# A change to a kernel

A Trainium2 kernel in raw Bass. Each change is traced through the code before it is run; then its result is given, and at the end why.

## The inputs

From the reference program:

~~~python
D_MODEL = 1024
BATCH = 1
SEQ = 512
DEPTH = 2
DEC_BATCH = 8
DEC_SEQ = 1
PAST_LEN = 4096
PAGE_SIZE = 128
N_MIXERS = 2
N_RET_LAYERS = (DEPTH + N_MIXERS - 1) // N_MIXERS
N_GDN_LAYERS = DEPTH // N_MIXERS
RET_HEADS = 4
RET_DK = D_MODEL // RET_HEADS
RET_DV = 2 * RET_DK
RET_IN = 2 * RET_HEADS * RET_DK + 2 * RET_HEADS * RET_DV
RET_CHUNK = 64
ROPE_BASE = 10000.0
GDN_HEADS = 8
GDN_DK = 128
GDN_DV = 128
GDN_QKV = GDN_HEADS * (2 * GDN_DK + GDN_DV)
GDN_IN = GDN_QKV + GDN_HEADS * GDN_DV + 2 * GDN_HEADS
CONV_W = 4
GDN_CHUNK = 64
D_FF = 2816
EPS = 1e-6
kernel_name = 'retention_gdn_macaron_decode_step'
_drawn_inputs = setup_inputs
def setup_inputs(seed: int = 0) -> dict:
    key = jax.random.key(seed)
    ks = jax.random.split(key, 17)
    f32 = jnp.float32
    def nrm(k, shape, scale):
        return jax.random.normal(k, shape, f32) * scale
    x_prompt = nrm(ks[0], (BATCH, SEQ, D_MODEL), 1.0)
    x_sample = nrm(ks[1], (DEC_BATCH, DEC_SEQ, D_MODEL), 1.0)
    state_ret = nrm(ks[2], (N_RET_LAYERS, DEC_BATCH, RET_HEADS, RET_DK, RET_DV), 1.0)
    state_gdn = nrm(ks[3], (N_GDN_LAYERS, DEC_BATCH, GDN_HEADS, GDN_DK, GDN_DV), 0.5)
    state_gdn_conv = nrm(ks[4], (N_GDN_LAYERS, DEC_BATCH, CONV_W - 1, GDN_QKV), 1.0)
    norm_g = 1.0 + nrm(ks[5], (DEPTH, 3, D_MODEL), 0.05)
    ffn_gu = nrm(ks[6], (DEPTH, 2, D_MODEL, 2 * D_FF), D_MODEL ** -0.5)
    ffn_down = nrm(ks[7], (DEPTH, 2, D_FF, D_MODEL), D_FF ** -0.5)
    ret_w_in = nrm(ks[8], (N_RET_LAYERS, D_MODEL, RET_IN), D_MODEL ** -0.5)
    ret_w_out = nrm(ks[9], (N_RET_LAYERS, RET_HEADS * RET_DV, D_MODEL), (RET_HEADS * RET_DV) ** -0.5)
    gdn_w_in = nrm(ks[10], (N_GDN_LAYERS, D_MODEL, GDN_IN), D_MODEL ** -0.5)
    gdn_conv_w = nrm(ks[11], (N_GDN_LAYERS, CONV_W, GDN_QKV), CONV_W ** -0.5)
    gdn_a_log = jnp.log(jax.random.uniform(ks[12], (N_GDN_LAYERS, GDN_HEADS), f32, 1.0, 16.0))
    dt = jnp.exp(jax.random.uniform(ks[13], (N_GDN_LAYERS, GDN_HEADS), f32, math.log(1e-3), math.log(1e-1)))
    gdn_dt_bias = dt + jnp.log(-jnp.expm1(-dt))
    gdn_norm_w = 1.0 + nrm(ks[14], (N_GDN_LAYERS, GDN_DV), 0.05)
    gdn_w_out = nrm(ks[15], (N_GDN_LAYERS, GDN_HEADS * GDN_DV, D_MODEL), (GDN_HEADS * GDN_DV) ** -0.5)
    final_g = 1.0 + nrm(ks[16], (D_MODEL,), 0.05)
    return {'x_prompt': x_prompt, 'x_sample': x_sample, 'state_ret': state_ret, 'state_gdn': state_gdn,
            'state_gdn_conv': state_gdn_conv, 'norm_g': norm_g, 'ffn_gu': ffn_gu, 'ffn_down': ffn_down,
            'ret_w_in': ret_w_in, 'ret_w_out': ret_w_out, 'gdn_w_in': gdn_w_in, 'gdn_conv_w': gdn_conv_w,
            'gdn_a_log': gdn_a_log, 'gdn_dt_bias': gdn_dt_bias, 'gdn_norm_w': gdn_norm_w,
            'gdn_w_out': gdn_w_out, 'final_g': final_g}
def setup_inputs(seed=0):
    import zlib
    import numpy as np
    out = dict(_drawn_inputs(seed))
    spreads = {}
    factors = {'gdn_norm_w': 2.707}
    for name, (base, spread) in spreads.items():
        noise = np.random.default_rng([zlib.crc32(name.encode()), seed]).standard_normal(out[name].shape)
        drawn = base * np.exp(spread * noise) if base else spread * noise
        out[name] = __import__('jax').numpy.asarray(drawn.astype(out[name].dtype))
    for name, factor in factors.items():
        out[name] = (out[name] * factor).astype(out[name].dtype)
    return out
~~~

## The kernel

This version passes the check below. Parts that the changes do not touch are left out, as marked.

~~~python
from contextlib import ExitStack
import concourse.bass as bass
from concourse import mybir
F32 = mybir.dt.float32
F32R = mybir.dt.float32r
ALU = mybir.AluOpType
ACT = mybir.ActivationFunctionType
P = 128
D, SEQ, DEC = 1024, 512, 8
KT = D // P
NTOK = SEQ + DEC
HALF = NTOK // 2
# ... lines 13 to 15 left out
SLOT = 16 * P
RH, RK, RV = 4, 256, 512
RET_SCALE = RK ** -0.5
RING = 4
LOW = 32
# ... lines 21 to 26 left out
    def did(self, name):
        assert self.names[self.seen % len(self.names)] == name, (name, self.names[self.seen % len(self.names)])
        self.seen += 1
        return 1
RET_T = Steps("p0 p1 p23 k01 v0 v1 v2 k23 v3 vs o0 o1 o2 o3 s0 s1 n "
              "b0 b1 b2 b3 q0 q1 b4 b5 q2 q3 b6 b7 q4 q5 q6 q7 ns")
RET_V = Steps("q k pt0 pt1 pt23 k01 k23 vlo ro u0 u1 on0 u2 u3 y0 lo0 on1 u4 u5 y1 lo1 on2 u6 u7 y2 lo2 on3 "
              "os ossq rs osn ys2 yh2 yl2 y3 ys yh lo3 yl")
RET_A = Steps("v0 v1 v2 v3 vs o0 sq0 o1 sq1 o2 sq2 o3 sq3 s0 s1 root "
# ... lines 36 to 39 left out
GH, GG, GC, LV = 8, 4, 4, 6
GDN_SLOTS, GDN_UNITS = 10, 24
GDN_SLOT_DONE = [0, 2, 4, 6, 8, 10, 12, 14, 16, 20, 24]
TAPS = 4
U_LEN = TAPS - 1 + SEQ + TAPS * DEC
C_LEN = U_LEN - (TAPS - 1)
# ... lines 46 to 59 stand in the diff
                        out += [f"os{GC * p + b}" for b in early[l]]
# ... lines 61 to 68 stand in the diff
PRE_T = Steps("cw ba tb bcol blast smp")
PRE_V = Steps("wg cw pk bf ba y m d di z w p0 p1 p2 p3 p4 p5 p6 l r sp a bcol cdl kd beb sma smb eab")
# ... lines 71 to 73 left out
SPREAD_AFTER = {12: [0], 13: [1, 2, 3], 14: [4, 5, 6, 7]}
GDN_T = Steps(" ".join([
# ... lines 76 to 93 stand in the diff
    def __init__(self, kind, slots, units, cols, norm, index):
        self.per_slot, self.per_unit = max(slots, units) // slots, max(slots, units) // units
        self.kind, self.slots, self.units, self.cols, self.norm, self.index = kind, slots, units, cols, norm, index
# ... lines 97 to 100 left out
def plan():
# ... lines 102 to 113 left out
    slot, unit, part = 0, KT, KT
    for n, ph in enumerate(phases):
        ph.slot0, ph.unit0, ph.part0 = slot, unit, part
        slot, unit = slot + ph.slots, unit + ph.units
        part += max(ph.slots, ph.units)
        ph.next_cols = phases[n + 1].cols if n + 1 < len(phases) else 0
# ... lines 120 to 130 left out
def build(nc, a, outs):
    with ExitStack() as ctx:
        def sb(name, shape, dt=F32, stack=ctx):
            return stack.enter_context(nc.sbuf_tensor(name, shape, dt))
# ... lines 135 to 140 left out
        wh = sb("wh", [P, 2, SLOT], F32R)
        wl = sb("wl", [P, 2, SLOT], F32R)
# ... lines 143 to 146 left out
        eps = sb("eps", [P, 1])
        ssq = sb("ssq", [P, NTOK])
        sq = sb("sq", [P, 2, NTOK])
        rinv = sb("rinv", [P, NTOK])
        ps = ctx.enter_context(nc.psum_tensor("ps", [P, 8, 512], F32))
        def pair(u):
            return ps[:, 2 * (u % 2):2 * (u % 2) + 2, 0:HALF]
        def halves(ap):
            return ap.rearrange("p (h t) -> p h t", h=2)
        w_landed = [sem("w_landed0"), sem("w_landed1")]
        w_high = sem("w_high")
        w_low = sem("w_low")
        parts_done = sem("parts_done")
        acc_free = sem("acc_free")
# ... lines 161 to 187 left out
        gdn_t, gdn_v, gdn_a, gdn_p = sem("gdn_t"), sem("gdn_v"), sem("gdn_a"), sem("gdn_p")
# ... lines 189 to 193 left out
        eps_set = sem("eps_set")
        rst_zero = sem("rst_zero")
# ... lines 196 to 206 left out
            return t[:].rearrange("p h n -> p (h n)")
        def gather(n):
# ... lines 209 to 214 stand in the diff
            xin = sb("xin", [P, 4, D], stack=st)
# ... lines 216 to 243 left out
        with ExitStack() as st:
            with ExitStack() as sc:
# ... lines 246 to 249 left out
                norm_w = sb("norm_w", [P, 1], stack=sc)
# ... lines 251 to 254 left out
            with ExitStack() as sc:
                sb("ffn_below", [P, FFN_WORDS], stack=sc)
                wba = sb("wba", [P, KT, 2 * GH], stack=sc)
# ... lines 258 to 263 stand in the diff
            gs = sb("gs", [P, GG, P], stack=st)
# ... lines 265 to 285 left out
            with ExitStack() as sc:
                names = "d1 d2 eb kb kd vb m mt t1 la lb u".split()
# ... lines 288 to 299 stand in the diff
        levels = [gcon[:, (3 + n) * P:(4 + n) * P] for n in range(7)]
# ... lines 301 to 380 left out
        def _(pool):
# ... lines 382 to 449 left out
            def gdn_body(ph, g):
                T, V, A, Q = GDN_T, GDN_V, GDN_A, GDN_P
# ... lines 452 to 462 left out
                pool.wait_ge(gdn_a, A("cse2", g))
# ... lines 464 to 466 left out
                    pool.dma_start(cols(outs[7][0, b]), c_out[4 + 4 * b:7 + 4 * b]).then_inc(c_stored, 16)
# ... lines 468 to 473 stand in the diff
                            pool.wait_ge(c_stored, 144 * (g + 1))
                        add(ch["d1"][:], ch["dd"][:], every(biglo), ALU.add).then_inc(gdn_p, Q.did(f"n1.{c}"))
                    for l in range(1, LV + 1):
                        for c, ch in both:
                            if l < 3:
                                pool.wait_ge(gdn_v, V(f"m0.{c}" if l == 2 else f"L.{c}", g))
                            if l > 2:
                                pool.wait_ge(gdn_t, T(f"t{l - 2}.{c}", g))
                            add(ch["lb" if l % 2 else "la"][:], ch["d1"][:], every(levels[l]), ALU.mult).then_inc(gdn_p, Q.did(f"l{l}.{c}"))
                        if l in (2, 4):
                            for b in range(GC * p + l - 2, GC * p + l):
                                pool.wait_ge(g_landed[b % RING], 32 * g + 16 * p + 16)
                                pool.wait_ge(gdn_t, T(f"r{p}", g))
                                mine = g_ring[:, b % RING]
                                add(mine, mine, heads(eab[:, 0, h0:h0 + GG, b]), ALU.mult).then_inc(gdn_p, Q.did(f"se{b}"))
                    for c, ch in both:
                        pool.wait_ge(gdn_v, V("s0" if c == 0 else f"S.{c - 1}", g))
                        add(gs2[:], gs[:], heads(cdrep[:, c, h0:h0 + GG]), ALU.mult).then_inc(gdn_p, Q.did(f"s2.{c}"))
                    for b in range(GC * p, GC * p + GC):
                        pool.wait_ge(gdn_v, V(f"sn{b}", g))
                        pool.dma_start(state(outs[6], b), g_ring[:, b % RING]).then_inc(g_stored[b % RING], 16)
                    if p == 0:
                        for b in range(RING):
# ... lines 497 to 504 stand in the diff
                if ph.kind == "gdn":
# ... lines 506 to 528 left out
        def _(pe):
# ... lines 530 to 542 left out
            def products(q, s, n_tiles, col0, step, high, low, kt0, first, last_):
                for t in range(n_tiles):
                    c = col0 + t * step
                    hi_w, lo_w = wh[:, s, c:c + P], wl[:, s, c:c + P]
                    begin, end = first and t == 0, last_ and t == n_tiles - 1
                    for w_, v, b_, e_ in ((hi_w, high, begin, False), (hi_w, low, False, False), (lo_w, high, False, end)):
                        for h in range(2):
                            m_ = nc.tensor.matmul(ps[:, 2 * q + h, 0:HALF], w_, v[:, kt0 + t, h * HALF:(h + 1) * HALF],
                                                  start=b_, stop=e_)
                return m_
# ... lines 553 to 740 left out
            def gdn_body(ph, g):
                T, V, A, Q = GDN_T, GDN_V, GDN_A, GDN_P
                h0 = g * GG
                def v(name):
                    pe.wait_ge(gdn_v, V(name, g))
                def act_(name):
                    pe.wait_ge(gdn_a, A(name, g))
                def did(m_, name):
                    m_.then_inc(gdn_t, T.did(name))
# ... lines 750 to 774 left out
                if g == 0:
# ... lines 776 to 782 stand in the diff
                def unit(n):
                    if n % 2 == 0:
                        pe.wait_ge(w_low, ph.slot0 + GDN_SLOTS * g + n // 2 + 1)
                    pe.wait_ge(acc_free, ph.unit0 + GDN_UNITS * g + n - 1)
                    in_products(n % 2, (n // 2) % 2, False, n % 2).then_inc(parts_done, 1)
                for n in range(15):
# ... lines 789 to 794 left out
                    if n in LENGTH_AFTER:
# ... lines 796 to 820 stand in the diff
                                                      gq[:, h, SEQ + b:SEQ + b + 1], start=True, stop=True)
                            did(m_, f"os{b}")
                for p in range(2):
                    both = [(2 * p + x_, 4 - 4 * x_, chain[x_]) for x_ in range(2)]
# ... lines 825 to 827 left out
                    for c, bb, ch in both:
                        at_ = slice(c * P, (c + 1) * P)
                        if p == 0 and c == 1:
                            unit(15)
                            pe.wait_ge(acc_free, ph.unit0 + GDN_UNITS * g + 16)
                        v(f"aut.{c}")
                        did(nc.tensor.matmul(ps[:, bb, :], ones[:], ch["t1"][:].rearrange("p h n -> p (h n)"), start=True, stop=True), f"br.{c}")
                        for n, src, name in ((1, gk, "kt"), (2, gv, "vt")):
# ... lines 836 to 844 stand in the diff
                        for h in range(GG):
                            m_ = nc.tensor.matmul(ps[:, bb + 1, h * P:(h + 1) * P], gk[:, h, at_], gq[:, h, at_], start=True, stop=True)
# ... lines 847 to 856 left out
                    for l in range(1, LV + 1):
                        for c, bb, ch in both:
# ... lines 859 to 861 left out
                            else:
                                v(f"a{l - 1}.{c}")
# ... lines 864 to 869 stand in the diff
                                v(f"dd.{c}")
                                act_(f"eb.{c}")
# ... lines 872 to 876 left out
                            sample_step(p, l, 1 + c % 2)
# ... lines 878 to 883 stand in the diff
                    for c, bb, ch in both:
# ... lines 885 to 890 stand in the diff
                        for h in range(GG):
                            o = ps[:, bb + 1, h * P:(h + 1) * P]
                            nc.tensor.matmul(o, gs[:, h, :], ch["eb"][:, h, :], start=True, stop=False)
# ... lines 894 to 928 stand in the diff
                    gdn_pre(ph)
# ... lines 930 to 980 left out
        def _(act):
            def split(ph, k, s, cols, done=None):
                act.wait_ge(w_landed[s], 16 * (k - s) + 32)
                if not isinstance(k, int) or k >= 2:
                    act.wait_ge(parts_done, ph.slot_done(k - 2) if done is None else done)
                nc.scalar.activation(wh[:, s, 0:cols], raw[:, s, 0:cols], ACT.Copy).then_inc(w_high, 1)
# ... lines 987 to 1069 left out
            def gdn_body(ph, g, last):
                T, V, A, Q = GDN_T, GDN_V, GDN_A, GDN_P
# ... lines 1072 to 1074 left out
                def t_(name):
                    act.wait_ge(gdn_t, T(name, g))
                def v(name):
                    act.wait_ge(gdn_v, V(name, g))
                t_("ct")
                nc.scalar.activation(c_old[:], ps[:, 6, 0:12 * 3 * DEC], ACT.Copy).then_inc(gdn_a, A.did("ctc"))
                for n in range(12):
# ... lines 1082 to 1095 left out
                    if n < 8:
                        if n == 0:
                            act.wait_ge(x_ssq, KT * ph.norm)
                        if n >= 2:
                            t_(f"ln{n - 2}")
                        act.wait_ge(gdn_a, A(f"si{n}", g))
                        nc.scalar.activation(sq[:, n % 2, :], dst[:, n % 4, :], ACT.Square).then_inc(gdn_a, A.did(f"sq{n}"))
                    if n == 9:
                        t_("ln7")
                        act.wait_ge(eps_set, 6)
                        nc.scalar.activation(halves(roots[:]), ps[0:GH, 4:6, 0:HALF], ACT.Sqrt, scale=scale_q[:, 0:1], bias=eps_q[:, 0:1])\
# ... lines 1107 to 1114 stand in the diff
                        v(f"dd.{c}")
                        copy(ch["eb"][:], bb, f"eb.{c}", ACT.Exp)
                        act.wait_ge(gdn_p, Q(f"n1.{c}", g))
                        nc.scalar.activation(ch["d1"][:], ch["d1"][:], ACT.Exp, scale=-1.0).then_inc(gdn_a, A.did(f"d1.{c}"))
                    for c, bb, ch in both:
                        v(f"n2.{c}")
# ... lines 1121 to 1126 stand in the diff
                    for l in range(1, LV + 1):
                        for c, bb, ch in both:
                            if l < LV:
# ... lines 1130 to 1132 left out
                                nc.scalar.activation(dst, none.broadcast_to([P, dst.shape[1], 2 ** l]), ACT.Copy)\
                                    .then_inc(gdn_a, A.did(f"z{l}.{c}"))
                        for c, bb, ch in both:
                            t_(f"t{l}.{c}")
                            nc.scalar.activation(blocks(flat(ch["t1"]), l, 1), blocks(ps[:, bb + 3, :], l, 1), ACT.Copy).then_inc(gdn_a, A.did(f"t{l}.{c}"))
                    for c, bb, ch in both:
                        t_(f"u.{c}")
# ... lines 1140 to 1163 stand in the diff
                    if last:
                        act.wait_ge(acc_free, ph.unit0 + GDN_UNITS * g + 16 + n + 1)
                        scaled(ph.norm, n, n % 2, False)
            for ph in phases:
# ... lines 1168 to 1192 left out
                if ph.kind == "down":
                    def body(i, last):
                        for q in range(2):
# ... lines 1196 to 1203 left out
                            nc.scalar.activation(xh[:, t, :], x[:, t, :], ACT.Copy,
                                                 scale=gains[:, bass.ds(KT * ph.norm + t, 1)]).then_inc(x_high, 1)
# ... lines 1206 to 1215 left out
        def _(dve):
            def split(ph, k, s, cols):
                dve.wait_ge(w_high, k + 1)
                nc.vector.tensor_tensor(wl[:, s, 0:cols], raw[:, s, 0:cols], wh[:, s, 0:cols].bitcast(F32),
                                        ALU.subtract).then_inc(w_low, 1)
# ... lines 1221 to 1238 left out
            def ret_body(ph, h, last):
# ... lines 1240 to 1248 left out
                V, A, T = RET_V, RET_A, RET_T
# ... lines 1250 to 1320 left out
                        nc.vector.tensor_copy(o_s[:].rearrange("p e b -> p (e b)"), ps[:, 7, 0:4 * DEC]).then_inc(ret_v, V.did("os"))
# ... lines 1322 to 1428 left out
            def gdn_body(ph, g, last):
                T, V, A, Q = GDN_T, GDN_V, GDN_A, GDN_P
# ... lines 1431 to 1434 left out
                def t_(name):
                    dve.wait_ge(gdn_t, T(name, g))
                def v(name):
                    dve.wait_ge(gdn_v, V(name, g))
                def act_(name):
                    dve.wait_ge(gdn_a, A(name, g))
                def did(m_, name):
                    m_.then_inc(gdn_v, V.did(name))
# ... lines 1443 to 1449 left out
                for n in range(12):
# ... lines 1451 to 1466 left out
                    w_ = lambda j: conv_w[:, j, (n // 4) * GH + h0 + n % 4:(n // 4) * GH + h0 + n % 4 + 1]
# ... lines 1468 to 1476 left out
                    if n == 10:
# ... lines 1478 to 1484 stand in the diff
                def gate_unit(n):
                    dve.wait_ge(parts_done, ph.part0 + GDN_UNITS * g + 12 + n + 1)
                    nc.vector.tensor_tensor(halves(gz[:, n, :]), pair(n), halves(rinv[:]), ALU.mult).then_inc(acc_free, 1)
                for n in range(3):
# ... lines 1489 to 1491 left out
                    for m in SPREAD_AFTER.get(12 + n, []):
                        t_(f"bc{m}")
                        dst = (gq, gk)[m // 4][:, m % 4, :]
                        b_ = 4 + 2 * (m % 2)
                        did(nc.vector.tensor_tensor(halves(dst), halves(dst), ps[:, b_:b_ + 2, 0:HALF], ALU.mult), f"dq{m}")
                def sample_step(p, l):
                    tt = nc.vector.tensor_tensor
                    first = GC * p
                    if l == 1:
                        t_(f"r{p}")
                        w_, at_ = wt[:, :, first:first + GC], slice(first, first + GC)
                        r_ = ps[:, 1, 0:GG * GC].rearrange("p (h b) -> p h b", h=GG)
                        did(tt(w_, r_, eab[:, 0, h0:h0 + GG, at_], ALU.mult), f"wa{p}")
                        v(f"wa{p}")
                        did(tt(w_, gv[:, :, SEQ + first:SEQ + first + GC], w_, ALU.subtract), f"wb{p}")
                        v(f"wb{p}")
                        did(tt(w_, w_, eab[:, 1, h0:h0 + GG, at_], ALU.mult), f"wc{p}")
                        v(f"wc{p}")
                    if l in (2, 4):
                        for b in range(first + l - 2, first + l):
                            t_(f"wr{b}")
                            did(tt(dg[b % 2], by_head(5 - 4 * (b % 2)), heads(gk[:, :, SEQ + b]), ALU.mult), f"kw{b}")
                            dve.wait_ge(gdn_p, Q(f"se{b}", g))
                            v(f"kw{b}")
                            did(tt(g_ring[:, b % RING], g_ring[:, b % RING], dg[b % 2], ALU.add), f"sn{b}")
                    if l in (3, 5):
                        for b in range(first + l - 3, first + l - 1):
                            t_(f"os{b}")
                            did(nc.vector.tensor_copy(gq[:, :, SEQ + b], ps[:, 5 - 4 * (b % 2), 0:GG]), f"oz{b}")
                    if l in (1, 3):
                        if l == 3:
# ... lines 1523 to 1528 stand in the diff
                    tt = nc.vector.tensor_tensor
                    hs = lambda t, c: heads(t[:, c, h0:h0 + GG])
# ... lines 1531 to 1538 left out
                    for c, bb, ch in both:
# ... lines 1540 to 1545 left out
                        did(tt(ch["kd"][:], by_head(bb + 1), hs(kdcol, c), ALU.mult), f"kd.{c}")
                        t_(f"vt.{c}")
# ... lines 1548 to 1553 stand in the diff
                        for h in range(GG):
                            m_ = nc.vector.scalar_tensor_tensor(ch["d1"][:, h, :], by_head(bb + 3)[:, h, :], small[:, 6, c, h0 + h:h0 + h + 1],
# ... lines 1556 to 1561 left out
                    for c, bb, ch in both:
# ... lines 1563 to 1565 left out
                        act_(f"eb.{c}")
                        did(tt(ch["eb"][:], gq[:, :, c * P:(c + 1) * P], ch["eb"][:], ALU.mult), f"qd.{c}")
# ... lines 1568 to 1573 stand in the diff
                            v(f"m0.{c}" if l == 1 else f"b{l - 1}.{c}")
                            mine = blocks(flat(ch["mt"]), l, 1)
                            did(tt(mine, mine, blocks(ps[:, bb, :], l, 1), ALU.subtract), f"a{l}.{c}")
                            if l < LV:
                                t_(f"b{l}.{c}")
# ... lines 1579 to 1613 stand in the diff
                        scaled_low(ph.norm, n)
# ... lines 1615 to 1736 left out
~~~

## The check

Each version is built for the chip and then run in the instruction-level simulator with its race detector on. The run must end, and the outputs must be finite and agree with the reference within bounds. A version can fail by a data race, a semaphore race, a deadlock, NaN or inf, wrong values, a read of memory that it has not written, or a refusal by the build. The simulator fills memory that was never written with NaN and refuses most reads of bytes that still belong to an earlier tile. The race detector takes semaphore waits and drains, with what follows from them, as order. Queue order serves between TensorE's matmuls and transposes, except in the row-tile case below; on another engine it does not order a compute instruction's write after an earlier compute instruction's read, whatever the distance. It also counts as data races, when nothing orders them, two engines on one PSUM bank and 32-partition quadrant, reads included; two matmuls from different row tiles of one tiling mode into one bank and quadrant; and two Pool instructions in which different Q7 cores both read or both write the same 16 partitions, the cores being counted from each operand's start partition. A wait on an engine's compute instruction covers its earlier compute instructions. Most reads of SBUF or PSUM bytes last written under another tensor's name are refused, padding included.

## Change 1, to the kernel above

~~~diff
--- before.py
+++ after.py
@@ -46,14 +46,20 @@
 TAIL = U_LEN - SEQ
 FFN_WORDS = (2 + 2 * FT) * NTOK
 GDN_WORDS = 24560
-def pairs(before, level, late, samples=None, early={}):
+def pairs(before, level, late, samples=None, early={}, norm={}):
     out = []
     for p in range(2):
         both = (2 * p, 2 * p + 1)
-        for group in before:
-            out += [f"{n}.{c}" for c in both for n in group.split()]
+        extra = lambda at_: norm.get(at_, "").split() if p else []
+        out += extra("start")
+        for i, group in enumerate(before):
+            for c in both:
+                out += [f"{n}.{c}" for n in group.split()]
+                out += extra(f"before{i}.{c}")
         for l in range(1, LV + 1):
             for group in level:
+                if group == "a b" and l == LV:
+                    out += extra("last level")
                 for c in both:
                     out += [f"{n}{l}.{c}" for n in group.split() if not (l == LV and n in ("b", "z"))]
                     if group == "a b" and l in early and c % 2 == 0:
@@ -61,8 +67,11 @@
             if samples and l in samples:
                 out += [f"{n}{p}" for n in samples[l][0].split()]
                 out += [f"{n}{GC * p + b}" for b in samples[l][1] for n in samples[l][2].split()]
+            out += extra(f"level{l}")
         for group in late:
-            out += [f"{n}.{c}" for c in both for n in group.split()]
+            for c in both:
+                for n in group.split():
+                    out += [f"{n}.{c}"] + extra(f"{n}.{c}")
     return " ".join(out)
 def each(n, *names):
     return " ".join(f"{m}{i}" for i in range(n) for m in names)
@@ -76,18 +85,22 @@
     "ct", " ".join((f"cs{TURN_AFTER[n]} " if n in TURN_AFTER else "") + (f"ln{LENGTH_AFTER[n]} " if n in LENGTH_AFTER else "")
                    + " ".join(f"bc{m}" for m in SPREAD_AFTER.get(n, [])) for n in range(16)),
     pairs(["br kt vt kk", "qk mt"], ["t", "a b"], ["u wk", "w o s"],
-          early={3: (0,), 5: (2,)}, samples={1: ("r", (), ""), 2: ("", (0, 1), "wr"), 3: ("", (1,), "os"), 4: ("", (2, 3), "wr"), 5: ("", (3,), "os")}),
-    each(4, "nn"), each(4, "nb")]))
+          early={3: (0,), 5: (2,)}, samples={1: ("r", (), ""), 2: ("", (0, 1), "wr"), 3: ("", (1,), "os"), 4: ("", (2, 3), "wr"), 5: ("", (3,), "os")},
+          norm={"before0.2": each(4, "nnA"), "last level": each(4, "nbA"), "w.2": "hu0", "s.2": "hu1", "w.3": "hu2"}),
+    "hu3 hu4", each(4, "nnB"), "hu5 hu6 hu7", each(4, "nbB")]))
 GDN_V = Steps(" ".join([
     "uz s0", each(11, "ux", "ca", "cb", "cc", "cd"), "ri rh rl ux11 ca11 cb11 cc11 cd11", each(8, "dq"),
     pairs(["aut", "dd kb kd vb n2", "L l0 m0", "pt qd"], ["a b"], ["W S"],
           {1: ("wa wb wc", (0, 1), "dg"), 2: ("", (0, 1), "kw sn"), 3: ("", (0, 1, 2, 3), "oz"), 4: ("", (2, 3), "kw sn"),
-           5: ("", (2, 3), "oz")}).replace("oz2 oz3", "dg2 dg3", 1).replace("oz6 oz7", "dg6 dg7", 1),
-    "rn rnh rnl y0 yz0 y1 yz1 lo0 y2 yz2 lo1 y3 yz3 lo2 lo3"]))
+           5: ("", (2, 3), "oz")},
+          norm={"before1.2": "ssA", "level4": "rnA", "level5": "rhA rlA", "last level": "yA0 yA1", "level6": "yzA0 yzA1 loA0 loA1",
+                "S.2": "xa0", "W.3": "xa1", "S.3": "xa2"}).replace("oz2 oz3", "dg2 dg3", 1).replace("oz6 oz7", "dg6 dg7", 1),
+    "xa3 xa4 rnB rhB rlB xa5 xa6 yB0 yzB0 yB1 yzB1 xa7 loB0 yB2 yzB2 loB1 yB3 yzB3 loB2 loB3"]))
 GDN_A = Steps(" ".join([
     "ctc", each(4, "si", "sq"), "si4 cse0 sq4 si5 sq5 si6 sq6 si7 sq7 si8 cse1 si9 rt si10 si11 cse2",
-    pairs(["eb d1", "d2", "mt"], ["z", "t"], ["u wk", "oc"]),
-    "sz", each(4, "nsq"), "nrt", each(4, "hi")]))
+    pairs(["eb d1", "d2", "mt"], ["z", "t"], ["u wk", "oc"],
+          norm={"start": each(4, "sqA"), "before1.3": "sz rtA", "wk.2": "hiA0 hiA1"}),
+    each(4, "sqB"), "rtB", each(4, "hiB")]))
 GDN_P = Steps(" ".join([
     pairs(["n1"], ["l"], ["s2"], {2: ("", (0, 1), "se"), 4: ("", (2, 3), "se")})]))
 class Phase:
@@ -209,6 +222,8 @@
             return one_col[:, GH - 1 - n:2 * GH - 1 - n]
         def spread(n):
             return gpick[:, n:n + 1].broadcast_to([LOW + GH, P])
+        def by_two(bank):
+            return ps[:, bank, :].rearrange("p (h n) -> p h n", h=2)
         def by_head(bank, n=P):
             return ps[:, bank, 0:GG * n].rearrange("p (h n) -> p h n", h=GG)
         with ExitStack() as st:
@@ -258,6 +273,9 @@
                 conv_rows = sb("conv_rows", [TAPS * 3 * GH, P], stack=sc)
                 gpick_in = sb("gpick_in", [LOW + GH, GH], stack=sc)
             gq = sb("gq", [P, GG, NTOK], stack=st)
+            with ExitStack() as sc:
+                gyh = sb("gyh", [P, GG, NTOK], F32R, stack=sc)
+                gyl = sb("gyl", [P, GG, NTOK], F32R, stack=sc)
             gk = sb("gk", [P, GG, NTOK], stack=st)
             gv = sb("gv", [P, GG, NTOK], stack=st)
             gz = sb("gz", [P, GG, NTOK], stack=st)
@@ -288,12 +306,8 @@
                 chain = [{n: sb(f"{n}_{x_}", [P, GG, P], stack=sc) for n in names} for x_ in range(2)]
                 for ch in chain:
                     ch["dd"], ch["wk"] = ch["u"], ch["lb"]
-            with ExitStack() as sc:
-                gyh = sb("gyh", [P, GG, NTOK], F32R, stack=sc)
-                gyl = sb("gyl", [P, GG, NTOK], F32R, stack=sc)
-                gsq = sb("gsq", [P, 4, NTOK], stack=sc)
-                roots_o = sb("roots_o", [GH, NTOK], stack=sc)
-                rst_o = sb("rst_o", [LOW + GH, NTOK], F32R, stack=sc)
+        gsq, roots_o, rst_o = gk, gv[0:GH, 0, :], gyl[0:LOW + GH, 1, :]
+        part = {"A": slice(0, 2 * P), "B": slice(2 * P, NTOK)}
         wt = ssq[:, 0:GG * DEC].rearrange("p (h b) -> p h b", h=GG)
         dg = [sq[:, n, 0:GG * P].rearrange("p (h n) -> p h n", h=GG) for n in range(2)]
         ut, negup, biglo = (gcon[:, n * P:(n + 1) * P] for n in range(3))
@@ -468,6 +482,9 @@
                 add = lambda o, i0, i1, op: nc.gpsimd.tensor_tensor(o, i0, i1, op)
                 for p in range(2):
                     both = [(2 * p + x_, chain[x_]) for x_ in range(2)]
+                    if p:
+                        pool.wait_ge(gdn_t, T("vt.1", g))
+                        nc.gpsimd.memset(rst_o[:, part["A"]].bitcast(F32), 0.0).then_inc(rst_zero, 1)
                     for c, ch in both:
                         pool.wait_ge(gdn_v, V(f"dd.{c}", g))
                         if p == 0:
@@ -497,8 +514,8 @@
                             pool.wait_ge(g_stored[b], 32 * g + 16)
                             pool.wait_ge(gdn_t, T(f"os{b}", g))
                             pool.dma_start(g_ring[:, b], state(a["state_gdn"], b + RING)).then_inc(g_landed[b], 16)
+                nc.gpsimd.memset(rst_o[:, part["B"]].bitcast(F32), 0.0).then_inc(rst_zero, 1)
                 pool.wait_ge(gdn_v, V("S.3", g))
-                nc.gpsimd.memset(rst_o[:].bitcast(F32), 0.0).then_inc(rst_zero, 1)
                 pool.dma_start(outs[3][0, 0, h0:h0 + GG].rearrange("h p e -> p h e"), gs[:]).then_inc(gs_stored, 16)
             sum_squares(0)
             for ph in phases:
@@ -776,7 +793,7 @@
                     pe.wait_ge(ssq_root, ph.norm)
                 pe.wait_ge(c_landed, 16 * (g + 1))
                 if g:
-                    pe.wait_ge(gdn_v, GDN_V("yz3", g - 1))
+                    pe.wait_ge(gdn_v, GDN_V("yzB3", g - 1))
                 for n in range(12):
                     m_ = nc.tensor.transpose(ps[:, 6, n * 24:(n + 1) * 24], c_in[:, n // 4, (n % 4) * P:(n % 4 + 1) * P], ident[0:24, 0:24])
                 did(m_, "ct")
@@ -796,25 +813,42 @@
                         lengths(LENGTH_AFTER[n])
                     for m in SPREAD_AFTER.get(n, []):
                         spread_out(m)
+                def out_part(n, name, t):
+                    w_ = slice((n % 4) * P + t * 4 * P, (n % 4 + 1) * P + t * 4 * P)
+                    hi_w, lo_w, at_ = wh[:, n // 4, w_], wl[:, n // 4, w_], part[name]
+                    o = ps[:, 7 - 4 * (n % 2), 0:at_.stop - at_.start]
+                    nc.tensor.matmul(o, hi_w, gyh[:, t, at_], start=t == 0, stop=False)
+                    nc.tensor.matmul(o, hi_w, gyl[:, t, at_], start=False, stop=False)
+                    return nc.tensor.matmul(o, lo_w, gyh[:, t, at_], start=False, stop=t == GG - 1)
+                def first_half(n):
+                    if n % 4 == 0:
+                        pe.wait_ge(w_low, ph.slot0 + GDN_SLOTS * g + 8 + n // 4 + 1)
+                    if n == 0:
+                        v("loA1")
+                    if n >= 2:
+                        v(f"xa{n - 2}")
+                    for t in range(GG):
+                        m_ = out_part(n, "A", t)
+                    did(m_, f"hu{n}")
                 v("dq7")
                 act_("si11")
-                def sample_step(p, l, part):
+                def sample_step(p, l, step):
                     if l == 1:
-                        if part == 0:
+                        if step == 0:
                             v("pt.1" if p == 0 else "pt.3")
-                        for b in (GC * p + part,) if part < 2 else (GC * p + 2, GC * p + 3):
+                        for b in (GC * p + step,) if step < 2 else (GC * p + 2, GC * p + 3):
                             pe.wait_ge(g_landed[b % RING], 32 * g + 16 * p + 16)
                             for h in range(GG):
                                 m_ = nc.tensor.matmul(ps[:, 1, h * GC + b % GC:h * GC + b % GC + 1], g_ring[:, b % RING, h, :],
                                                       gk[:, h, SEQ + b:SEQ + b + 1], start=True, stop=True)
-                        if part == 2:
+                        if step == 2:
                             did(m_, f"r{p}")
-                    if l in (2, 4) and part == 2:
+                    if l in (2, 4) and step == 2:
                         for b in range(GC * p + l - 2, GC * p + l):
                             v(f"dg{b}")
                             did(nc.tensor.matmul(ps[:, 5 - 4 * (b % 2), :], ones[:], sq[:, b % 2, 0:GG * P], start=True, stop=True), f"wr{b}")
-                    if l in (3, 5) and part:
-                        for b in (GC * p + l - 4 + part,):
+                    if l in (3, 5) and step:
+                        for b in (GC * p + l - 4 + step,):
                             v(f"sn{b}")
                             for h in range(GG):
                                 m_ = nc.tensor.matmul(ps[:, 5 - 4 * (b % 2), h:h + 1], g_ring[:, b % RING, h, :],
@@ -836,9 +870,16 @@
                             for h in range(GG):
                                 m_ = nc.tensor.transpose(ps[:, bb + n, h * P:(h + 1) * P], src[:, h, at_], ident[:])
                             did(m_, f"{name}.{c}")
+                        if c == 3:
+                            v("ssA")
                         for h in range(GG):
                             m_ = nc.tensor.matmul(ps[:, bb + 3, h * P:(h + 1) * P], gk[:, h, at_], gk[:, h, at_], start=True, stop=True)
                         did(m_, f"kk.{c}")
+                        if c == 2:
+                            for h in range(GG):
+                                act_(f"sqA{h}")
+                                did(nc.tensor.matmul(ps[0:GH, 3, part["A"]], gather(h), gsq[:, h, part["A"]], start=h == 0, stop=h == GG - 1),
+                                    f"nnA{h}")
                     for c, bb, ch in both:
                         at_ = slice(c * P, (c + 1) * P)
                         v(f"kd.{c}")
@@ -864,6 +905,12 @@
                                 act_(f"t{l - 1}.{c}")
                             four(bb + 3, ch["lb" if l % 2 else "la"], ch["mt"], f"t{l}.{c}")
                         sample_step(p, l, 0)
+                        if p and l == LV:
+                            v("oz7")
+                            v("rlA")
+                            for h in range(GG):
+                                did(nc.tensor.matmul(ps[:, 5 - 4 * (h // 2), (h % 2) * 2 * P:(h % 2 + 1) * 2 * P], spread(h), rst_o[:, part["A"]],
+                                                     start=True, stop=True), f"nbA{h}")
                         for c, bb, ch in both:
                             act_(f"t{l}.{c}")
                             if l == 1:
@@ -878,6 +925,8 @@
                     for c, bb, ch in both:
                         v(f"a{LV}.{c}")
                         v(f"oz{GC * p + GC - 1}")
+                        if p:
+                            v(f"yA{c - 2}")
                         four(bb + 1, ch["mt"], ch["vb"], f"u.{c}")
                         act_(f"t{LV}.{c}")
                         four(bb + 3, ch["kb"], ch["mt"], f"wk.{c}")
@@ -885,6 +934,8 @@
                         act_(f"wk.{c}")
                         v("s0" if c == 0 else f"S.{c - 1}")
                         four(bb, ch["wk"], gs, f"w.{c}")
+                        if p:
+                            first_half(2 * (c - 2))
                         act_(f"u.{c}")
                         v(f"W.{c}")
                         v(f"qd.{c}")
@@ -894,35 +945,36 @@
                             m_ = nc.tensor.matmul(o, ch["u"][:, h, :], ch["d2"][:, h, :], start=False, stop=True)
                         did(m_, f"o.{c}")
                         four(bb + 2, ch["kd"], ch["u"], f"s.{c}")
+                        if c == 2:
+                            act_("wk.3")
+                            first_half(1)
+                first_half(3)
+                first_half(4)
                 for h in range(GG):
-                    act_(f"nsq{h}")
-                    for q in range(2):
-                        m_ = nc.tensor.matmul(ps[0:GH, 2 + q, 0:HALF], gather(h), gsq[:, h, q * HALF:(q + 1) * HALF],
-                                              start=h == 0, stop=h == GG - 1)
-                    did(m_, f"nn{h}")
-                v("rnl")
+                    act_(f"sqB{h}")
+                    if h == 0:
+                        v("W.2")
+                    did(nc.tensor.matmul(ps[0:GH, 4, 0:NTOK - 2 * P], gather(h), gsq[:, h, part["B"]], start=h == 0, stop=h == GG - 1), f"nnB{h}")
+                for n in (5, 6, 7):
+                    first_half(n)
+                v("rlB")
+                v("W.3")
+                v("S.2")
                 for h in range(GG):
-                    if h >= 2:
-                        v(f"y{h - 2}")
-                    for q in range(2):
-                        m_ = nc.tensor.matmul(ps[:, 4 + 2 * (h % 2) + q, 0:HALF], spread(h), rst_o[:, q * HALF:(q + 1) * HALF],
-                                              start=True, stop=True)
-                    did(m_, f"nb{h}")
-                slot0, unit0 = ph.slot0 + GDN_SLOTS * g + 8, ph.unit0 + GDN_UNITS * g + 16
-                pe.wait_ge(w_low, slot0 + 1)
+                    did(nc.tensor.matmul(ps[:, (5, 6, 0, 1)[h], 0:NTOK - 2 * P], spread(h), rst_o[:, part["B"]], start=True, stop=True), f"nbB{h}")
                 for t in range(GG):
-                    v(f"lo{t}")
+                    v(f"loB{t}")
                     for n in range(2):
                         if t == 0:
-                            pe.wait_ge(acc_free, unit0 + n - 1)
-                        m_ = products(n, 0, 1, n * P + t * 4 * P, 4 * P, gyh, gyl, t, t == 0, t == GG - 1)
+                            v(f"xa{6 + n}")
+                        m_ = out_part(n, "B", t)
                         if t == GG - 1:
                             m_.then_inc(parts_done, 1)
                 for n in range(2, KT):
-                    if n == 4:
-                        pe.wait_ge(w_low, slot0 + 2)
-                    pe.wait_ge(acc_free, unit0 + n - 1)
-                    products(n % 2, n // 4, 4, (n % 4) * P, 4 * P, gyh, gyl, 0, True, True).then_inc(parts_done, 1)
+                    pe.wait_ge(acc_free, ph.unit0 + GDN_UNITS * g + 16 + n - 1)
+                    for t in range(GG):
+                        m_ = out_part(n, "B", t)
+                    m_.then_inc(parts_done, 1)
             for ph in phases:
                 if ph.kind == "gdn":
                     first_units(ph, False)
@@ -1107,8 +1159,18 @@
                             .then_inc(gdn_a, A.did("rt"))
                 split_next(6)
                 split_next(7)
+                def square(h, name):
+                    nc.scalar.activation(gsq[:, h, part[name]], gq[:, h, part[name]], ACT.Square).then_inc(gdn_a, A.did(f"sq{name}{h}"))
+                def root(name, sums):
+                    nc.scalar.activation(roots_o[:, part[name]], sums, ACT.Sqrt, scale=1.0 / P, bias=eps[0:GH, 0:1])\
+                        .then_inc(gdn_a, A.did(f"rt{name}"))
                 for p in range(2):
                     both = [(2 * p + x_, 4 - 4 * x_, chain[x_]) for x_ in range(2)]
+                    if p:
+                        act.wait_ge(gdn_a, A("oc.1", g))
+                        t_("vt.1")
+                        for h in range(GG):
+                            square(h, "A")
                     def copy(dst, bank, name, f_=ACT.Copy):
                         nc.scalar.activation(dst, by_head(bank), f_).then_inc(gdn_a, A.did(name))
                     for c, bb, ch in both:
@@ -1121,6 +1183,11 @@
                         nc.scalar.activation(ch["d2"][:], ch["d2"][:], ACT.Exp).then_inc(gdn_a, A.did(f"d2.{c}"))
                     if p == 0:
                         split_next(8)
+                    else:
+                        act.wait_ge(acc_free, ph.unit0 + GDN_UNITS * g + 16)
+                        nc.scalar.activation(gz[:], gz[:], ACT.Silu).then_inc(gdn_a, A.did("sz"))
+                        v("ssA")
+                        root("A", roots_o[:, part["A"]])
                     for c, bb, ch in both:
                         t_(f"mt.{c}")
                         copy(ch["mt"][:], bb + 2, f"mt.{c}")
@@ -1140,24 +1207,24 @@
                         copy(ch["u"][:], bb + 1, f"u.{c}")
                         t_(f"wk.{c}")
                         copy(ch["wk"][:], bb + 3, f"wk.{c}")
+                        if c == 2:
+                            for n in range(2):
+                                v(f"yzA{n}")
+                                both_ = slice(2 * n, 2 * n + 2)
+                                nc.scalar.activation(gyh[:, both_, part["A"]], gq[:, both_, part["A"]], ACT.Copy).then_inc(gdn_a, A.did(f"hiA{n}"))
                     for c, bb, ch in both:
                         t_(f"o.{c}")
                         nc.scalar.activation(gq[:, :, c * P:(c + 1) * P], by_head(bb + 1), ACT.Copy).then_inc(gdn_a, A.did(f"oc.{c}"))
-                act.wait_ge(acc_free, ph.unit0 + GDN_UNITS * g + 16)
-                nc.scalar.activation(gz[:], gz[:], ACT.Silu).then_inc(gdn_a, A.did("sz"))
-                v("S.3")
                 v("oz7")
-                t_("s.3")
                 for h in range(GG):
                     if h == 0:
                         act.wait_ge(gdn_a, A("oc.3", g))
-                    nc.scalar.activation(gsq[:, h, :], gq[:, h, :], ACT.Square).then_inc(gdn_a, A.did(f"nsq{h}"))
-                t_("nn3")
-                nc.scalar.activation(halves(roots_o[:]), ps[0:GH, 2:4, 0:HALF], ACT.Sqrt, scale=1.0 / P, bias=eps[0:GH, 0:1])\
-                    .then_inc(gdn_a, A.did("nrt"))
+                    square(h, "B")
+                t_("nnB3")
+                root("B", ps[0:GH, 4, 0:NTOK - 2 * P])
                 for h in range(GG):
-                    v(f"yz{h}")
-                    nc.scalar.activation(gyh[:, h, :], gq[:, h, :], ACT.Copy).then_inc(gdn_a, A.did(f"hi{h}"))
+                    v(f"yzB{h}")
+                    nc.scalar.activation(gyh[:, h, part["B"]], gq[:, h, part["B"]], ACT.Copy).then_inc(gdn_a, A.did(f"hiB{h}"))
                 for n in range(KT):
                     if n == 3:
                         split_next(9)
@@ -1478,7 +1545,7 @@
                         act_("rt")
                         did(nc.vector.reciprocal(roots[:], roots[:]), "ri")
                         v("ri")
-                        dve.wait_ge(rst_zero, 2 * g + 1)
+                        dve.wait_ge(rst_zero, 3 * g + 1)
                         did(nc.vector.tensor_copy(rst[0:GH, :], roots[:]), "rh")
                         v("rh")
                         did(nc.vector.tensor_tensor(rst[LOW:LOW + GH, :], roots[:], rst[0:GH, :].bitcast(F32), ALU.subtract), "rl")
@@ -1523,6 +1590,20 @@
                             v(f"sn{first + 1}")
                         for b in range(first + l - 1, first + l + 1):
                             did(tt(dg[b % 2], every(ident[:]), heads(wt[:, :, b]), ALU.mult), f"dg{b}")
+                def inverse(name):
+                    act_(f"rt{name}")
+                    did(nc.vector.reciprocal(roots_o[:, part[name]], roots_o[:, part[name]]), f"rn{name}")
+                def inverse_split(name):
+                    hi_, lo_ = rst_o[0:GH, part[name]], rst_o[LOW:LOW + GH, part[name]]
+                    v(f"rn{name}")
+                    dve.wait_ge(rst_zero, 3 * g + (2 if name == "A" else 3))
+                    did(nc.vector.tensor_copy(hi_, roots_o[:, part[name]]), f"rh{name}")
+                    v(f"rh{name}")
+                    did(nc.vector.tensor_tensor(lo_, roots_o[:, part[name]], hi_.bitcast(F32), ALU.subtract), f"rl{name}")
+                def out_add(n):
+                    t_(f"hu{n}")
+                    xt = x[:, n, part["A"]]
+                    did(nc.vector.tensor_tensor(xt, ps[:, 7 - 4 * (n % 2), 0:2 * P], xt, ALU.add), f"xa{n}")
                 v("dq7")
                 for p in range(2):
                     both = [(2 * p + x_, 4 - 4 * x_, chain[x_]) for x_ in range(2)]
@@ -1548,6 +1629,9 @@
                         did(tt(ch["vb"][:], by_head(bb + 2), heads(small[:, 6, c, h0:h0 + GG]), ALU.mult), f"vb.{c}")
                         v(f"dd.{c}")
                         did(tt(ch["d2"][:], ch["dd"][:], every(negup), ALU.add), f"n2.{c}")
+                        if c == 2:
+                            t_("nnA3")
+                            did(nc.vector.tensor_copy(roots_o[:, part["A"]], ps[0:GH, 3, part["A"]]), "ssA")
                     for c, bb, ch in both:
                         t_(f"kk.{c}")
                         act_(f"d1.{c}")
@@ -1568,6 +1652,11 @@
                     if p == 0:
                         split_next(8)
                     for l in range(1, LV + 1):
+                        if p and l == LV:
+                            for n in range(2):
+                                mine = gq[:, 2 * n:2 * n + 2, part["A"]]
+                                t_(f"nbA{2 * n + 1}")
+                                did(nc.vector.scalar_tensor_tensor(mine, mine, norm_w[:, 0:1], by_two(5 - 4 * n), ALU.mult, ALU.mult), f"yA{n}")
                         for c, bb, ch in both:
                             t_(f"a{l}.{c}")
                             act_(f"mt.{c}" if l == 1 else f"t{l}.{c}")
@@ -1579,35 +1668,56 @@
                                 mine = blocks(flat(ch["m"]), l, 0)
                                 did(tt(mine, mine, blocks(ps[:, bb + 2, :], l, 0), ALU.subtract), f"b{l}.{c}")
                         sample_step(p, l)
+                        if p and l == 4:
+                            inverse("A")
+                        if p and l == 5:
+                            inverse_split("A")
+                        if p and l == LV:
+                            act_("sz")
+                            for n in range(2):
+                                mine = gq[:, 2 * n:2 * n + 2, part["A"]]
+                                v(f"yA{n}")
+                                did(tt(mine, mine, gz[:, 2 * n:2 * n + 2, part["A"]], ALU.mult), f"yzA{n}")
+                            for n in range(2):
+                                both_ = slice(2 * n, 2 * n + 2)
+                                act_(f"hiA{n}")
+                                t_("nbA3")
+                                did(tt(gyl[:, both_, part["A"]], gq[:, both_, part["A"]], gyh[:, both_, part["A"]].bitcast(F32), ALU.subtract), f"loA{n}")
                     for c, bb, ch in both:
                         t_(f"w.{c}")
                         act_(f"u.{c}")
                         did(tt(ch["u"][:], ch["u"][:], by_head(bb), ALU.subtract), f"W.{c}")
+                        if c == 3:
+                            out_add(1)
                         t_(f"s.{c}")
                         dve.wait_ge(gdn_p, Q(f"s2.{c}", g))
                         did(tt(gs[:], gs2[:], by_head(bb + 2), ALU.add), f"S.{c}")
-                act_("nrt")
-                did(nc.vector.reciprocal(roots_o[:], roots_o[:]), "rn")
-                v("rn")
-                dve.wait_ge(rst_zero, 2 * g + 2)
-                did(nc.vector.tensor_copy(rst_o[0:GH, :], roots_o[:]), "rnh")
-                v("rnh")
-                did(nc.vector.tensor_tensor(rst_o[LOW:LOW + GH, :], roots_o[:], rst_o[0:GH, :].bitcast(F32), ALU.subtract), "rnl")
-                act_("sz")
+                        if p:
+                            out_add(2 * (c - 2))
+                out_add(3)
+                out_add(4)
+                inverse("B")
+                inverse_split("B")
+                out_add(5)
+                out_add(6)
                 for h in range(GG):
-                    t_(f"nb{h}")
-                    b_ = 4 + 2 * (h % 2)
-                    mine = halves(gq[:, h, :])
-                    did(nc.vector.scalar_tensor_tensor(mine, mine, norm_w[:, 0:1], ps[:, b_:b_ + 2, 0:HALF], ALU.mult, ALU.mult), f"y{h}")
-                    v(f"y{h}")
-                    did(nc.vector.tensor_tensor(gq[:, h, :], gq[:, h, :], gz[:, h, :], ALU.mult), f"yz{h}")
+                    t_(f"nbB{h}")
+                    mine = gq[:, h, part["B"]]
+                    did(nc.vector.scalar_tensor_tensor(mine, mine, norm_w[:, 0:1], ps[:, (5, 6, 0, 1)[h], 0:NTOK - 2 * P], ALU.mult, ALU.mult), f"yB{h}")
+                    v(f"yB{h}")
+                    did(nc.vector.tensor_tensor(mine, mine, gz[:, h, part["B"]], ALU.mult), f"yzB{h}")
+                    if h == 1:
+                        out_add(7)
                     for low in ((), (0,), (1,), (2, 3))[h]:
-                        act_(f"hi{low}")
-                        did(nc.vector.tensor_tensor(gyl[:, low, :], gq[:, low, :], gyh[:, low, :].bitcast(F32), ALU.subtract), f"lo{low}")
+                        act_(f"hiB{low}")
+                        if low == 0:
+                            t_("nbB3")
+                        did(nc.vector.tensor_tensor(gyl[:, low, part["B"]], gq[:, low, part["B"]], gyh[:, low, part["B"]].bitcast(F32), ALU.subtract),
+                            f"loB{low}")
                 for n in range(KT):
                     dve.wait_ge(parts_done, ph.part0 + GDN_UNITS * g + 16 + n + 1)
-                    xt = halves(x[:, n, :])
-                    nc.vector.tensor_tensor(xt, pair(n), xt, ALU.add).then_inc(acc_free, 1)
+                    xt = x[:, n, part["B"]]
+                    nc.vector.tensor_tensor(xt, ps[:, 7 - 4 * (n % 2), 0:NTOK - 2 * P], xt, ALU.add).then_inc(acc_free, 1)
                     if n == 3:
                         split_next(9)
                     if last:
~~~

### Trace

1. The hunks, in order.
- `pairs` gains `norm` insertions for p = 1.
- `GDN_T/V/A` are rewritten with A/B halves, `hu`, `xa`.
- `by_two(bank)` is a new PSUM view.
- `gyh`, `gyl` are allocated after `gq` and released before `gk`, `gv`. `gsq` is now `gk`, `roots_o` is `gv[0:8,0,:]`, `rst_o` is `gyl[0:40,1,:]`. A is columns 0:256, B is 256:520.
- Pool: two `rst_o` memsets, so three `rst_zero` counts per group.
- PE: `yzB3` wait, `out_part`, `first_half` (banks 7/3), `nnA` (bank 3), `nbA` (5/1), `nnB` (4), `nbB` (5, 6, 0, 1), B projection (7/3).
- ACT: `sqA`, `sz`, `rtA`, `hiA` move inside p = 1; the B forms end the group.
- DVE: `ssA`, inverse, `yA/yzA/loA`, `out_add`, B tail.

2. Step names against code. T: `before0.2` puts `nnA` after `kk.2`; the code issues it at `c == 2` after `kk`. "last level" falls after `t6.2 t6.3` and before `a6`; so does the `nbA` code. Late: w.2 hu0 o.2 s.2 hu1 w.3 hu2 o.3 s.3, then hu3 hu4 nnB hu5 hu6 hu7 nbB. These agree. V: ssA after n2.2, rnA after level 4, rhA rlA after level 5, yA before a6, then yzA yzA loA loA; W.2 S.2 xa0 W.3 xa1 S.3 xa2; tail xa3 xa4 rnB rhB rlB xa5 xa6 yB0 yzB0 yB1 yzB1 xa7 loB0. The code matches, and the `oz` replacements still hit their first matches. A: sqA, eb/d1, d2, sz rtA, mt, and hiA after wk.2. This matches too, so the `did` assertion holds.

3. Overlay of `gyh` on `gk`. Does `sqA` overwrite live keys? Chunks 0 and 1 occupy A; `kk.1`, `qk.1` precede `o.1`, and ACT waits `oc.1`. Chunks 2, 3 and the samples lie in B. `hiA` then writes gyh A over the squares: ACT waited `ssA`, and DVE took that after `nnA3`. `sqB` waits `oc.3` and `oz7`, past `qk.3`, `r1`, `kw7`. `hiB` follows `rtB`, which waited `nnB3`. Every old reader is covered.

4. Overlay of `gyl` on `gv`. Pool zeroes partitions 0:40 of `gyl[:,1,0:256]` after `vt.1`. The B memset now comes before the `S.3` wait. Can it overtake `vt.3` or `wb1`, which reads gv 516:520? Pool already waited `sn4`..`sn7` for the state stores; `sn7` on DVE follows `vb.3` (behind `vt.3`) and `wb1`. That orders it. `roots_o` A is written by `ssA` as `gv`, rooted and inverted under that name. `loA0` overwrites heads 0 and 1 only after `rlA` (through `nbA`, `yA`, `hiA`) and with `t_("nbA3")`. `loB0` has the same chain and `t_("nbB3")`. `roots_o` B is first written by ACT after `nnB3`. All 40 `rst_o` rows have been written as `gyl`.

5. `rst_zero`. Group 0: `rst` at 1, A at 2, B at 3; group 1: 4, 5, 6. Waits 3g+1, 3g+2, 3g+3 match, with one incrementing engine.

6. PSUM, first part. `nnA` in bank 3 needs `wk.1` read; ACT does that before `sqA`. `kk.3` overwrites bank 3 only after `v("ssA")`. DVE reaches `ssA` after n2.2, which needs only c = 2 products, so no cycle. `nbA` fills 256+256 columns of banks 5 and 1 after `oz7`, the last sample reader. `u.2` waits `yA0`, `u.3` waits `yA1`. `by_two(5-4*n)` gives heads 0,1 in bank 5 and 2,3 in bank 1, as written.

7. PSUM, projection. `first_half(0)` uses bank 7 after `act_("wk.2")`; `first_half(1)` bank 3 after `act_("wk.3")`; n = 2 waits `xa0`, n = 7 waits `xa5`. `nnB` in bank 4 waits `W.2`. `nbB`: bank 5 free by oc.2, 6 by S.2, 0 by W.3, 1 by oc.3. B projection: n = 0 waits `xa6`, n = 1 `xa7`, n = 2 waits count 16+1, the add of unit 16. The next group's unit 0 uses banks 0,1, whose readers yB2/yB3 precede `yzB3`; unit 1 waits for all 24 g adds, so bank 3 is free. `ct` in bank 6 is covered by `yzB3`. Each accumulation holds its bank alone.

8. Can the engines wait in a ring at `loA`? DVE waits `hiA`; ACT takes it after `u.2`, `wk.2`; PE needs `a6.2`, `yA0`, `oz7`, `t6.2`, all earlier. PE `first_half(0)` then waits `loA1`, and DVE has nothing further to wait on before it. DVE `W.3`, `xa1` need w.3 and hu1; PE's w.3 needs `S.2`. `first_half(2)` needs `xa0`, issued before W.3. Tail: `rlB` needs rtB, nnB; nnB follows hu4, which needs xa2, available after s.3. `first_half(7)` needs xa5, which follows rlB and hu5. No ring.

9. Weights: `first_half(4)` waits for slot 9's split, but `split_next(9)` sits in the tail, behind `hiB`. Does slot 9 arrive too late? The helper's body is left out. `GDN_SLOT_DONE` has 20 after slot 8, and slot 10 reuses its buffer; `split_next(9)` at n == 3 fits exactly parts count 20, so the argument is k and the split is of k+1. Likewise `split_next(8)`, placed by unit 15, fits slot 9 needing parts 16. Then slots 8 and 9 are split before the p = 1 halves. Reuse of buffer 0 waits for part 20, after A halves 0..3 on PE. Part counts stay 16+8.

10. `x` A adds and B adds are disjoint columns; PE waits xa0..xa7 before the final parts increments, so the DVE and ACT scalings of full rows are ordered. The units' projection in `in_products` reads `xh`/`xl`, not `x`. Group 1 conv writes to gk/gv follow its own parts_done waits, behind the last gyh/gyl matmuls. The F32R operands keep their former dtypes; DVE ops read one PSUM tensor at most. The allocation shrinks.

11. No fault has been established. The riskiest access is the early B memset over `gv`, closed by Pool's wait on `sn7`; next is slot 9 in `first_half(4)`, whose helper is unprinted but whose counts fit. The forecast is that the outputs agree.

Verdict before the run: it passes the check (chance of passing: 84 in 100).

### Result

The version passed the check. It also gave the right result on a Trainium2 chip.

## Why change 1 passed

A near version failed with a data race:

~~~text
PsumBankConflict: PSUM bank conflict (core 0): Activation READ(ps) and the earlier PE WRITE(ps) both use PSUM bank 3, partitions 0-31, and nothing orders them: the earlier instruction is PE instruction #14316 and engine Activation is only synchronized with PE instructions through #14312.
Prior Instruction I-8385 :  PE Matmult out=[dt.float32@ps_set+1920:[[4096, 128], [1, 128]]] in=[dt.float32@gk_set+1944:[[2080, 128], [1, 128]], dt.float32@gk_set+1944:[[2080, 128], [1, 128]]] start_tensor_calc=True stop_tensor_calc=True tile_size=(128, 128) tile_position=(0, 0)  update:S[gdn_t]++1
[cut]
~~~

From that version to this one (the hunks that bear on the fault; one other is left out):

~~~diff
--- before.py
+++ after.py
@@ -94,5 +94,5 @@
           {1: ("wa wb wc", (0, 1), "dg"), 2: ("", (0, 1), "kw sn"), 3: ("", (0, 1, 2, 3), "oz"), 4: ("", (2, 3), "kw sn"),
            5: ("", (2, 3), "oz")},
-          norm={"level4": "rnA", "level5": "rhA rlA", "last level": "yA0 yA1", "level6": "yzA0 yzA1 loA0 loA1",
+          norm={"before1.2": "ssA", "level4": "rnA", "level5": "rhA rlA", "last level": "yA0 yA1", "level6": "yzA0 yzA1 loA0 loA1",
                 "S.2": "xa0", "W.3": "xa1", "S.3": "xa2"}).replace("oz2 oz3", "dg2 dg3", 1).replace("oz6 oz7", "dg6 dg7", 1),
     "xa3 xa4 rnB rhB rlB xa5 xa6 yB0 yzB0 yB1 yzB1 xa7 loB0 yB2 yzB2 loB1 yB3 yzB3 loB2 loB3"]))
@@ -871,4 +871,6 @@
                                 m_ = nc.tensor.transpose(ps[:, bb + n, h * P:(h + 1) * P], src[:, h, at_], ident[:])
                             did(m_, f"{name}.{c}")
+                        if c == 3:
+                            v("ssA")
                         for h in range(GG):
                             m_ = nc.tensor.matmul(ps[:, bb + 3, h * P:(h + 1) * P], gk[:, h, at_], gk[:, h, at_], start=True, stop=True)
@@ -1160,8 +1162,6 @@
                 def square(h, name):
                     nc.scalar.activation(gsq[:, h, part[name]], gq[:, h, part[name]], ACT.Square).then_inc(gdn_a, A.did(f"sq{name}{h}"))
-                def root(name, bank):
-                    at_ = part[name]
-                    t_(f"nn{name}3")
-                    nc.scalar.activation(roots_o[:, at_], ps[0:GH, bank, 0:at_.stop - at_.start], ACT.Sqrt, scale=1.0 / P, bias=eps[0:GH, 0:1])\
+                def root(name, sums):
+                    nc.scalar.activation(roots_o[:, part[name]], sums, ACT.Sqrt, scale=1.0 / P, bias=eps[0:GH, 0:1])\
                         .then_inc(gdn_a, A.did(f"rt{name}"))
                 for p in range(2):
@@ -1187,5 +1187,6 @@
                         act.wait_ge(acc_free, ph.unit0 + GDN_UNITS * g + 16)
                         nc.scalar.activation(gz[:], gz[:], ACT.Silu).then_inc(gdn_a, A.did("sz"))
-                        root("A", 3)
+                        v("ssA")
+                        root("A", roots_o[:, part["A"]])
                     for c, bb, ch in both:
                         t_(f"mt.{c}")
@@ -1628,4 +1630,7 @@
                         v(f"dd.{c}")
                         did(tt(ch["d2"][:], ch["dd"][:], every(negup), ALU.add), f"n2.{c}")
+                        if c == 2:
+                            t_("nnA3")
+                            did(nc.vector.tensor_copy(roots_o[:, part["A"]], ps[0:GH, 3, part["A"]]), "ssA")
                     for c, bb, ch in both:
                         t_(f"kk.{c}")
~~~

The tight place is bank 3 early in the second chunk pair. The `nnA` matmuls leave the sums of squares in `ps[0:GH, 3, part["A"]]`, and `kk.3` soon writes the same bank (`bb` is 0 for chunk 3). The passing version copies the sums out on DVE as `ssA`, after `t_("nnA3")`. PE holds `kk.3` with `v("ssA")`, and ACT takes the root from `roots_o` in SBUF.

In the near version `root("A", 3)` read the bank directly on ACT, and nothing held `kk.3` for it. The message names the pair's PE side: offset 1920 is 1536 + 384, bank 3, head 3. Its operand `gk_set+1944` is 1560 + 384, head 3 of chunk 3, so this is the last `kk.3` matmul. The ACT read is likely that square root. ACT was synchronized only through #14312, four before #14316, likely the last `vt.3` transpose, reached through `n2.3`, which follows `vb.3` on DVE.

The deciding rule is in the message: two engines on one PSUM bank and quadrant need an order. The Trainium skill's page "PSUM — Partial Sum Buffer" agrees and calls a collision a hardware error. The near version on a chip: not run.

The trace in hindsight. Step 6 decided it: it noted that "`kk.3` overwrites bank 3 only after `v("ssA")`" and ruled out a cycle. Step 10 is false in "The allocation shrinks". The removed block held 3 × 2080 + 2 × 520 = 7280 words per partition, but it shared its space with the chain tiles, 12 × 2 × 512 = 12288 words, so that scope's peak stays. Step 9 inferred the body of `split_next` from counts, and step 10 took the projection's operands and the next group's convolution waits from left-out lines. The pass settles the doubt over slot 9 in the simulator, and the right result on a chip agrees. Step 11 ranked the early B memset as riskiest; the near version broke in bank 3 instead.

To carry over. When a small result is parked in a PSUM bank that a later matmul reuses, check that the matmul waits for the reader of that result, on whichever engine reads it, and not only for the bank's earlier contents.
